# A change to a kernel

A Trainium2 kernel in raw Bass. Each change is traced through the code before it is run; then its result is given, and at the end why.

## The inputs

From the reference program:

~~~python
D_MODEL = 1024
BATCH = 1
SEQ = 256
DEPTH = 4
N_MIXERS = 3
EPS = 1e-6
SB_HEAD_DIM = 64
SB_HEADS = D_MODEL // SB_HEAD_DIM
Q_BLOCK = 128
CHUNK = 128
SG_WIDTH = D_MODEL
SG_GROUPS = 8
SG_HEAD_DIM = SG_WIDTH // SG_GROUPS
SSM_GROUP = 16
SSM_GROUPS = D_MODEL // SSM_GROUP
SSM_STATE = 64
DT_MIN = 1e-3
DT_MAX = 1e-1
D_FF = 2816
CONV_K = 3
N_A = (DEPTH + 2) // 3
N_B = (DEPTH + 1) // 3
N_C = DEPTH // 3
DEPTH_2 = 1
GRID_W = 64
CTX_LEN = 256
ROPE_THETA = 10000.0
V_HEAD_DIM = 128
QK_NOPE_DIM = 128
QK_ROPE_DIM = 64
Q_LORA_RANK = 256
KV_LORA_RANK = 256
MLA_HEADS = D_MODEL // (2 * V_HEAD_DIM)
MLA_WIDTH = MLA_HEADS * V_HEAD_DIM
QK_HEAD_DIM = QK_NOPE_DIM + QK_ROPE_DIM
HGRN_KEY_DIM = 128
HGRN_VAL_DIM = 128
HGRN_HEADS = D_MODEL // (2 * HGRN_VAL_DIM)
HGRN_WIDTH = HGRN_HEADS * HGRN_KEY_DIM
CHUNK_2 = 64
MIX_WIDTH = MLA_WIDTH + HGRN_HEADS * HGRN_VAL_DIM
IN_COLS = sum(IN_SIZES)
D_FF_2 = -(-8 * D_MODEL // (3 * 256)) * 256
_drawn_inputs = setup_inputs
def setup_inputs(seed=0):
    out = dict(first_inputs(seed))
    for name, value in second_inputs(seed + 1).items():
        if name != "x":
            out[name + "_2"] = value
    return out
def setup_inputs(seed=0):
    import zlib
    import numpy as np
    out = dict(_drawn_inputs(seed))
    spreads = {}
    factors = {'sg_norm_g': 2.915,
     'ssm_lam_re': 8.0,
     'ssm_log_dt': 2.725,
     'ssm_b_re': 3.581,
     'ssm_b_im': 3.573,
     'ssm_c_re': 3.613,
     'ssm_c_im': 3.474,
     'ffn_conv_b': 4.426,
     'ctx_2': 4.007,
     'g_norm_mix_2': 3.686,
     'g_norm_ffn_2': 3.736,
     'g_q_norm_2': 8.0,
     'w_uq_2': 2.977,
     'g_kv_norm_2': 8.0,
     'lb_fwd_2': 7.446,
     'lb_bwd_2': 8.0,
     'g_hgrn_norm_2': 8.0}
    for name, (base, spread) in spreads.items():
        noise = np.random.default_rng([zlib.crc32(name.encode()), seed]).standard_normal(out[name].shape)
        drawn = base * np.exp(spread * noise) if base else spread * noise
        out[name] = __import__('jax').numpy.asarray(drawn.astype(out[name].dtype))
    for name, factor in factors.items():
        out[name] = (out[name] * factor).astype(out[name].dtype)
    return out
~~~

## The kernel

This version passes the check below. Parts that the changes do not touch are left out, as marked.

~~~python
from contextlib import ExitStack
import numpy as np
import concourse.bass as bass
from concourse import mybir
F32 = mybir.dt.float32
R32 = mybir.dt.float32r
BF16 = mybir.dt.bfloat16
ALU = mybir.AluOpType
ACT = mybir.ActivationFunctionType
AX = mybir.AxisListType
P = 128
T = 256
D = 1024
KT = D // P
# ... lines 15 to 39 left out
def step5(s):
    return s % 2, s // 2
def quarters(d):
    first, second, whole = slice(0, CH // 2), slice(CH // 2, CH), slice(0, CH)
    return ((first, whole), (second, second)) if d == 0 else ((first, first), (second, whole))
def vector_columns():
    at, n = {}, 0
    for name, k in (("norm_g", 4 * 2 * KT), ("final_norm_g", KT), ("sg_norm_g", KT), ("ssm_d", KT),
# ... lines 48 to 55 left out
GAINS = VC["sg_norm_g"]
CI, CNU, CNO, CON, CMK, CTR, CRT, CTB, CRO = 0, 128, 256, 384, 512, 640, 768, 832, 896
NCST = 960
QHEADS = 4
NOPE, ROPE = 128, 64
CH = 64
# ... lines 62 to 67 stand in the diff
        self.s = 0
        self.pp = 0
        self.norm = 0
        self.op = 0
        self.up = 0
        self.hid = 0
# ... lines 74 to 79 left out
def program(nc, wst, mst, crow, vec, cst, xin, sgw, sgb, sbc, ctxin, ropes, out):
    with ExitStack() as ctx:
# ... lines 82 to 88 left out
        XH = sb("XH", [P, KT, 2 * T], R32)
        XL = sb("XL", [P, KT, 2 * T], R32)
# ... lines 91 to 93 left out
        AR = sb("AR", [P, 20480])
        VEC = sb("VEC", [P, NVEC])
        CST = sb("CST", [P, NCST])
# ... lines 97 to 101 left out
        SM = sb("SM", [P, 512])
        PS = ctx.enter_context(nc.psum_tensor("PS", [P, 8, 512], F32))
        def ar(off, *shape):
            n = int(np.prod(shape))
            v = AR[:, off:off + n]
# ... lines 107 to 111 left out
        ident, negU, negones, ones = (CST[:, o:o + P] for o in (CI, CNU, CNO, CON))
        tril = CST[:, CTR:CTR + P]
        rt = CST[:, CRT:CRT + 64]
        def vcol(name, i):
            return VEC[:, VC[name] + i:VC[name] + i + 1]
        SCP = SM[:, 256:512].rearrange("p (k s) -> p k s", s=32)
        MROW = AR[:, 2048:2560]
        CROW = AR[:, 0:D]
        CSS, CRMS, CINV = (AR[:, 1840 + 2 * i:1842 + 2 * i] for i in range(3))
        ML = AR[:, 2048:4096], AR[:, 4096:6144]
        UA = ar(0, 2, 2, T)
        DG = AR[:, 1024:1280]
# ... lines 124 to 129 left out
        RSTX = AR[:, 1280:1536]
        B0 = 6144
        XN = ar(B0, KT, T)
        RMSC, RCOL = SM[:, 248:250], SM[:, 250:252]
        QK = ar(B0, 2 * KT, T)
        V = ar(B0 + 4096, 2, D)
        ZC = ar(B0 + 6144, 2, 768)
        EX = ar(B0 + 7680, 2, 768)
        LN = ar(B0 + 9216, 2, 768)
        SP = ar(B0 + 10752, 2, 768)
        WB = ar(B0 + 12288, 2, 768)
        GV = ar(B0, 2, D)
        GU = ar(B0 + 2048, KT, T)
        GS = ar(B0 + 4096, KT, T)
        GW = ar(B0 + 6144, 8, P)
        GB = ar(B0 + 7168, 8, P)
        GJ = ar(B0 + 8192, 2, D)
        TC = ar(B0 + 12288, 32, 64)
        TS = ar(B0 + 10240, 32, 64)
        MG = ar(B0 + 4096, 32, 64)
        U5 = ar(B0 + 6144, KT, T)
        CRE = ar(B0 + 8192, 32, 32)
        CIM = ar(B0 + 9216, 32, 32)
        BX = [[ar(B0 + 2048 * (1 - ph) + 1024 * ri, KT, P) for ri in range(2)] for ph in range(2)]
        C2RE, C2IM = ar(4096, 32, 32), ar(5120, 32, 32)
        C2D = [ar(B0 + 7168 + 512 * i, 32, 16) for i in range(2)]
        SBC = ar(B0 + 2048, 32, 64)
# ... lines 157 to 159 left out
        XB = [[ar(o + 1024 * ri, 32, 32) for ri in range(2)] for o in (B0, 4096)]
        X1T = ar(0, 32, 32)
        BT = ar(B0 + 6656, 32, 16)
        W5 = [[AR[:, 2048 * a + 512 * i:2048 * a + 512 * i + 512] for i in range(4)] for a in range(2)]
        def s5(i):
            return AR[:, B0 + 6144 + 32 * i:B0 + 6176 + 32 * i]
# ... lines 166 to 171 left out
        AR64, AI64, JRE, JIM, JA, JB, JC, JD = (SM[:, 32 * i:32 * i + 32] for i in range(8))
# ... lines 173 to 192 left out
        RT = [AR[0:64, MW + 2560:MW + 3584], AR[0:64, 4096:5120]]
        CB = [ar(o, 4, T) for o in (16384, 2048)]
        CA1 = [ar(o, 4, T) for o in (17408, 8192)]
        W1, W2, W3 = AR[:, 3072:4096], AR[:, 4096:5120], AR[:, 18432:19456]
# ... lines 197 to 206 left out
        EL = [SM[:, 80 + 16 * d:96 + 16 * d].rearrange("p (h c) -> p h c", c=4) for d in range(2)]
        names = ["const_in", "vec_in", "x_in", "sg_in", "s5_in", "w_hi", "w_lo", "w_used", "pp_taken",
                 "sq_ready", "norm_sum", "rms_ready", "rstd_ready", "xn_ready", "op_hi", "op_lo", "conv0",
                 "conv1", "silu_ready", "hid_ready", "hh_ready", "hl_ready", "x_in2", "gain_in", "square", "square_sum", "col_sum", "rmsc_ready",
                 "rcol_ready", "diag_ready", "row_sum", "rstd_row", "conv2", "gu_ready", "y_out", "acc_taken", "acc_ready", "setup",
                 "zc_ready", "ex_ready", "ln_ready", "sp_ready", "wb_ready", "sc_ready", "c_ready", "o_ready",
# ... lines 213 to 221 stand in the diff
                 "d1_ready", "e1_ready", "e2_ready", "qk_ready", "kwt", "kwt_out", "s0_sum", "s_ready",
                 "at_sum", "kd_sum", "at_out", "kd_out", "su_sum", "h_out", "h_sq", "h_sum", "h_rms", "h_y"]
        S = {n: sem(n) for n in names}
        w_loaded = [sem(f"w_loaded{i}") for i in range(RING)]
        block = ctx.enter_context(nc.Block())
        @block.sync
        def _(sp):
# ... lines 229 to 257 left out
            def late(n):
# ... lines 259 to 264 left out
                elif n > 9 or n < 8:
                    sp.wait_ge(S["ml_used"], n - 1)
# ... lines 267 to 287 left out
        def _(act):
# ... lines 289 to 307 left out
            def rms():
                act.wait_ge(S["norm_sum"], t.norm + 1)
                act.activation(RMS, PS[:, 6, 0:T], ACT.Sqrt, bias=vcol("eps", 0), scale=1.0 / D)\
                    .then_inc(S["rms_ready"], 1)
                t.norm += 1
            def context_high(p):
                if p > 3:
                    return
                for k in (2 * p, 2 * p + 1):
                    act.wait_ge(S["xn_ready"], t.xn + 1)
                    t.xn += 1
                    act.activation(XH[:, k, T:2 * T], XN[:, k, :], ACT.Identity, bias=MODV[:, k, 1:2])\
                        .then_inc(S["op_hi"], 1)
            def norm(shift=None, at=0):
                rms()
                for k in range(KT):
                    act.wait_ge(S["xn_ready"], t.xn + 1)
                    t.xn += 1
                    if shift is None:
                        act.activation(XH[:, k, at:at + T], XN[:, k, :], ACT.Copy).then_inc(S["op_hi"], 1)
                    else:
                        sh = MODV[:, shift[0] + k, shift[1]:shift[1] + 1]
                        act.activation(XH[:, k, at:at + T], XN[:, k, :], ACT.Identity, bias=sh)\
                            .then_inc(S["op_hi"], 1)
                t.op += KT
            def fresh(i, ready):
                for mp in range(4):
                    ready(mp)
                    for k in (2 * mp, 2 * mp + 1):
                        act.activation(XH[:, k, 0:T], XT[:, k, :], ACT.Identity, scale=vcol("norm_g", i * KT + k))\
                            .then_inc(S["op_hi"], 1)
# ... lines 339 to 341 left out
            def scales():
                ahead(t.u)
                act.wait_ge(S["col_sum"], t.free + 1)
                act.activation(RMSC, PS[:, 6, 0:2], ACT.Sqrt, bias=vcol("eps", 0), scale=1.0 / D)\
                    .then_inc(S["rmsc_ready"], 1)
                t.free += 1
                if t.free == 8:
                    act.wait_ge(S["ml_used"], 9)
                    act.activation(CRMS, CSS, ACT.Sqrt, bias=vcol("eps", 0), scale=1.0 / D).then_inc(S["ctx_rms"], 1)
# ... lines 351 to 433 left out
            def silu_row(n):
                act.wait_ge(S["c_in"], 16 * n)
                act.activation(CROW, CROW, ACT.Silu).then_inc(S["c_row"], 1)
            def attention(i):
# ... lines 438 to 457 left out
                for p in range(10):
# ... lines 459 to 469 left out
                    if p >= 2:
                        act.wait_ge(S["o_ready"], n0 + p - 1)
                        act.activation(XH[:, p - 2, T:2 * T], PS[:, 6 + p % 2, 0:T], ACT.Copy)\
                            .then_inc(S["op_hi"], 1)
# ... lines 474 to 476 left out
            def gating(i):
                scales()
                act.wait_ge(S["rcol_ready"], t.free)
                for n in range(4):
                    ahead(t.u)
                    used(t.u)
                    for c in range(2):
                        a = act.activation(GV[:, c, 256 * n:256 * n + 256], PS[:, 4 + t.pp % 2, c * T:(c + 1) * T],
                                           ACT.Gelu_apprx_tanh, scale=RCOL[:, c:c + 1])
# ... lines 486 to 489 left out
                act.activation(SM[:, 2:4], SM[:, 0:2], ACT.Sqrt, bias=vcol("eps", 0), scale=1.0 / D)\
                    .then_inc(S["grms_ready"], 1)
                for n in range(4):
# ... lines 493 to 495 left out
                    act.activation(gu, gu, ACT.Gelu_apprx_tanh).then_inc(S["gu_ready"], 1)
                    t.u += 1
                    t.pp += 1
                for n in range(4):
                    act.wait_ge(S["gy_ready"], n + 1)
                    act.activation(XH[:, 2 * n:2 * n + 2, T:2 * T], GU[:, 2 * n:2 * n + 2, :], ACT.Copy)\
                        .then_inc(S["op_hi"], 1)
# ... lines 503 to 523 left out
            def state_space(i):
# ... lines 525 to 528 left out
                    t.pp += 1
                    if n == 1:
                        turned(0)
                act.wait_ge(S["s5_k0"], 1)
                turned(1)
                act.activation(K0T, PS[:, 7, 0:256].rearrange("p (k n) -> p k n", n=32), ACT.Copy)\
                    .then_inc(S["s5_b"], 1)
# ... lines 536 to 544 stand in the diff
                        ahead(t.u)
                t.op += 4
                def ready(mp):
                    for j in (2 * mp, 2 * mp + 1):
                        ahead(t.u)
                        used(t.u)
                        act.activation(SG[:, j % 2, :], PS[:, 4 + t.pp % 2, T:2 * T], ACT.Sigmoid)\
# ... lines 552 to 557 left out
            def last_mixer():
                def wide(n):
                    return 4 + 2 * (n % 2)
                def taken(dst, src, **kw):
                    act.activation(dst, src, ACT.Copy, **kw).then_inc(S["wide_taken"], 1)
# ... lines 563 to 580 left out
                act.activation(RC, PS[:, 0, :], ACT.Sqrt, bias=vcol("eps", 0), scale=1.0 / 256)\
# ... lines 582 to 619 left out
                act.activation(RQ, PS[:, 1, 0:T], ACT.Sqrt, bias=vcol("eps", 0), scale=1.0 / 256)\
# ... lines 621 to 686 left out
                for k in range(4):
                    a = act.activation(XH[:, k, 0:T], QN[:, k, :], ACT.Copy)
                a.then_inc(S["op_hi"], 1)
# ... lines 690 to 694 left out
                for b in range(2):
                    act.wait_ge(S["h_sum"], b + 1)
                    act.activation(W3[:, 512 * b:512 * b + 512], PS[:, 2 + b, :], ACT.Sqrt, bias=vcol("eps", 0),
                                   scale=1.0 / P).then_inc(S["h_rms"], 1)
                for b in range(2):
                    act.wait_ge(S["h_y"], 3 + b)
                    act.activation(XH[:, 4 + 2 * b:6 + 2 * b, 0:T],
                                   W1[:, 512 * b:512 * b + 512].rearrange("p (h t) -> p h t", h=2), ACT.Copy)\
                        .then_inc(S["op_hi"], 1)
# ... lines 704 to 714 left out
            act.dma_start(CROW, crow).then_inc(S["c_in"], 16)
# ... lines 716 to 726 left out
            act.dma_start(CROW, crow).then_inc(S["c_in"], 16)
# ... lines 728 to 739 left out
        def _(dve):
            t = Tally()
            def split_lo(s, it=None):
# ... lines 743 to 745 left out
                dve.tensor_tensor(wlo[:, r, :], raw[:, u % RING, :], whi[:, r, :].bitcast(F32), ALU.subtract)\
# ... lines 747 to 753 left out
            def low(dst, src, hi, n):
                dve.wait_ge(S["op_hi"], n)
                dve.tensor_tensor(dst, src, hi.bitcast(F32), ALU.subtract).then_inc(S["op_lo"], 1)
# ... lines 757 to 761 left out
            def norm(g, src=XT, shift=None, at=0):
                rstd()
                for k in range(KT + 1):
# ... lines 765 to 767 left out
                    if k >= 1:
                        m = k - 1
                        if shift is None:
                            low(XL[:, m, at:at + T], XN[:, m, :], XH[:, m, at:at + T], t.op + k)
                        else:
                            dve.wait_ge(S["op_hi"], t.op + k)
                            sh = MODV[:, shift[0] + m, shift[1]:shift[1] + 1]
                            dve.scalar_tensor_tensor(XL[:, m, at:at + T], XN[:, m, :], sh,
                                                     XH[:, m, at:at + T].bitcast(F32), ALU.add, ALU.subtract)\
                                .then_inc(S["op_lo"], 1)
                t.op += KT
            def fresh_low(i, k):
                dve.wait_ge(S["op_hi"], t.op + k + 1)
                dve.scalar_tensor_tensor(XL[:, k, 0:T], XT[:, k, :], vcol("norm_g", i * KT + k),
                                         XH[:, k, 0:T].bitcast(F32), ALU.mult, ALU.subtract).then_inc(S["op_lo"], 1)
            def scales():
# ... lines 784 to 787 left out
                for c in range(2):
                    ins = dve.tensor_scalar(DG[:, c * P:(c + 1) * P], ident, RCOL[:, c:c + 1], None, ALU.mult)
                ins.then_inc(S["diag_ready"], 1)
                if t.free == 7:
                    dve.wait_ge(S["ctx_rms"], 1)
                    dve.reciprocal(CINV, CRMS).then_inc(S["ctx_inv"], 1)
# ... lines 794 to 797 left out
                if t.free == 8:
                    dve.wait_ge(S["ctx_inv"], 1)
                    for c in range(2):
                        ins = dve.tensor_scalar(DG[:, c * P:(c + 1) * P], ident, CINV[:, c:c + 1], None, ALU.mult)
                    ins.then_inc(S["ctx_diag"], 1)
# ... lines 803 to 815 left out
            def modulation_rows(n, bank):
                dve.tensor_copy(MROW, PS[:, bank, :]).then_inc(S["mod_rows"], 1)
# ... lines 818 to 830 left out
            def late_rows(n):
                if n in (0, 9):
                    dve.wait_ge(S["c_row"], n // 9 + 1)
# ... lines 834 to 838 left out
                ins.then_inc(S["ml_used"], 1)
            def late_sums():
                dve.wait_ge(S["ml_used"], 17)
# ... lines 842 to 845 left out
            def context_squares(n):
# ... lines 847 to 850 left out
                ins.then_inc(S["ml_used"], 1)
            def context_operand(p):
                if p == 0:
                    dve.wait_ge(S["ctx_in"], 32)
                    dve.wait_ge(S["ctx_row"], 1)
# ... lines 856 to 859 left out
                for k in (2 * p - 2, 2 * p - 1) if p else ():
                    dve.wait_ge(S["op_hi"], t.op + k + 1)
                    dve.scalar_tensor_tensor(XL[:, k, T:2 * T], XN[:, k, :], MODV[:, k, 1:2],
                                             XH[:, k, T:2 * T].bitcast(F32), ALU.add, ALU.subtract).then_inc(S["op_lo"], 1)
# ... lines 864 to 878 left out
            def ffn(layer, conv=True, aside=None, then=None):
                u0, q0, up0, hid0 = t.u, t.pp, t.up, t.hid
                def take(j, it=None):
                    k = 0 if it is None else it
                    u = u0 + 2 + 3 * (j // 2 - 1) + j % 2 if j >= 2 else u0 + j
                    bank = PS[:, 4 + (q0 + j) % 2, :].rearrange("p (a b) -> p a b", a=2)
# ... lines 885 to 887 left out
                def up(j, it=None):
                    k = 0 if it is None else it
                    bank = PS[:, 4 + (q0 + j) % 2, :].rearrange("p (a b) -> p a b", a=2)
# ... lines 891 to 906 left out
                    else:
# ... lines 908 to 910 left out
                        dve.tensor_tensor(HID[:, j % 2, :], bank[:, 0, :], SG[:, j % 2, :], ALU.mult)\
                            .then_inc(S["pp_taken"], 1)
                def hidden(h, it=None):
                    k = 0 if it is None else it
                    dve.wait_ge(S["hh_ready"], hid0 + h + 1 + k)
                    dve.tensor_tensor(HL[:, :, :], HID, HH[:, :, :].bitcast(F32), ALU.subtract)\
# ... lines 917 to 974 left out
            def attention(i):
# ... lines 976 to 993 left out
                for p in range(10):
# ... lines 995 to 1004 left out
                    if p >= 2:
                        low(XL[:, p - 2, T:2 * T], PS[:, 6 + p % 2, 0:T], XH[:, p - 2, T:2 * T], t.op + p - 1)
# ... lines 1007 to 1009 left out
            def angles(n):
                big = 12582912.0
                if n == 0:
# ... lines 1013 to 1016 left out
                    link(dve.tensor_scalar(NN, NN, big, None, ALU.subtract))
                    link(dve.tensor_tensor(PH, PH, NN, ALU.subtract))
                    link(dve.tensor_scalar(COS1, PH, 0.25, None, ALU.add))
                    link(dve.tensor_scalar(NN, COS1, big, None, ALU.add))
                    link(dve.scalar_tensor_tensor(COS1, NN, big, COS1, ALU.subtract, ALU.subtract))
                    link(dve.tensor_scalar(PH2, PH, 2.0, None, ALU.mult))
                    link(dve.tensor_scalar(NN, PH2, big, None, ALU.add))
                    link(dve.tensor_scalar(NN, NN, big, None, ALU.subtract))
                    link(dve.tensor_tensor(PH2, PH2, NN, ALU.subtract))
# ... lines 1026 to 1031 left out
                else:
                    dve.scalar_tensor_tensor((TS, TC)[n // 2], PHN, big, PHT, ALU.subtract, ALU.subtract)\
                        .then_inc(S["s5_angle"], 1)
                    dve.wait_ge(S["s5_angle"], n // 2 + 1)
            def gating(i):
# ... lines 1037 to 1058 left out
                for g in range(8):
                    if g % 2 == 0:
                        dve.wait_ge(S["mix_ready"], g // 2 + 1)
                    dve.scalar_tensor_tensor(
                        GS[:, g, :].rearrange("p (c t) -> p c t", c=2),
                        PS[:, g // 2, (g % 2) * T:(g % 2 + 1) * T].rearrange("p (c t) -> p c t", c=2),
                        vcol("sg_norm_g", g), GB[:, g, :].unsqueeze(1).broadcast_to([P, 2, P]),
                        ALU.mult, ALU.add).then_inc(S["gs_ready"], 1)
                for n in range(4):
# ... lines 1068 to 1074 left out
                    if n >= 1:
                        m = 2 * n - 2
                        low(XL[:, m:m + 2, T:2 * T], GU[:, m:m + 2, :], XH[:, m:m + 2, T:2 * T], t.op + n)
                low(XL[:, 6:8, T:2 * T], GU[:, 6:8, :], XH[:, 6:8, T:2 * T], t.op + 4)
# ... lines 1079 to 1085 left out
            def state_space(i):
                scales()
                dve.wait_ge(S["s5_set"], 1)
                dve.tensor_copy(AR64, AER)
                link(dve.tensor_copy(AI64, AEI))
                for n in range(4):
# ... lines 1092 to 1094 left out
                    scaled(U5[:, 2 * n:2 * n + 2, :])
# ... lines 1096 to 1098 left out
                def tables(s):
                    _, qd = step5(s)
                    return (AR[:, B0 + o + 512 * qd:B0 + o + 512 * qd + 512] for o in (12288, 10240, 4096))
                def pairs(v):
                    return v.rearrange("p (k q b) -> p k q b", k=2, q=4)
                def products(s):
                    wk = W5[s % 2]
                    tc, ts, _ = tables(s)
                    dve.wait_ge(S["bu_ready"], s // 2 + 1)
                    if s >= 2:
                        dve.wait_ge(S["y5_ready"], s - 1)
                    tok = slice(64 * (s % 2), 64 * (s % 2) + 64)
                    re, im = (PS[:, 0:4, o:o + 256].rearrange("p q (k t) -> p k q t", t=128)[:, :, :, tok] for o in (0, 256))
                    dve.tensor_tensor(pairs(wk[0]), re, pairs(tc), ALU.mult)
                    dve.tensor_tensor(pairs(wk[1]), im, pairs(ts), ALU.mult)
                    dve.tensor_tensor(pairs(wk[2]), im, pairs(tc), ALU.mult)
                    dve.tensor_tensor(pairs(wk[3]), re, pairs(ts), ALU.mult).then_inc(S["bu_mult"], 1)
                    dve.wait_ge(S["bu_mult"], s + 1)
                    dve.tensor_tensor(wk[0], wk[0], wk[1], ALU.add)
                    dve.tensor_tensor(wk[2], wk[2], wk[3], ALU.subtract).then_inc(S["v_ready"], 1)
                    dve.wait_ge(S["v_ready"], s + 1)
                def scans(s):
                    wk = W5[s % 2]
                    tc, ts, mg = tables(s)
                    c, qd = step5(s)
                    c8 = slice(8 * qd, 8 * qd + 8)
                    if c:
                        dve.wait_ge(S["jump"], 2 * qd + 2)
                        for v, j in ((wk[0], JRE), (wk[2], JIM)):
                            v0 = v.rearrange("p (a b) -> p a b", b=64)[:, :, 0]
                            ins = dve.tensor_tensor(v0, v0, j[:, c8], ALU.add)
                        link(ins)
                    dve.tensor_tensor_scan(wk[1], mg, wk[0], 0.0, ALU.mult, ALU.add)
# ... lines 1132 to 1167 stand in the diff
                t.op += 4
                ahead(t.u)
                for j in range(KT):
                    ahead(t.u)
                    if j == 1:
                        modulated(0, 7)
# ... lines 1174 to 1187 left out
            def last_mixer():
                raw_lb = VEC[:, VC["lb_fwd"]:VC["lb_fwd"] + 16].rearrange("p (d h r) -> p d h r", d=2, h=4)
                link(dve.tensor_tensor(LBM, raw_lb[:, :, :, 0], raw_lb[:, :, :, 1], ALU.max))
                link(dve.tensor_tensor(LBD[:, :, :, 0], raw_lb[:, :, :, 0], LBM, ALU.subtract))
                dve.tensor_tensor(LBD[:, :, :, 1], raw_lb[:, :, :, 1], LBM, ALU.subtract).then_inc(S["lb_d"], 1)
# ... lines 1193 to 1200 left out
                for i, (c, r, g) in enumerate(((CKV, RC, "g_kv"), (CQ, RQ, "g_q"))):
# ... lines 1202 to 1206 left out
                    for k in range(2):
                        dve.scalar_tensor_tensor(c[:, k, :], c[:, k, :], vcol(g, k), r, ALU.mult, ALU.mult)\
# ... lines 1209 to 1230 left out
                def context_sums(d, part):
# ... lines 1232 to 1244 left out
                    if part == 1:
                        dve.tensor_tensor(RS[d], RS[d], GL[d][:, 1], ALU.subtract).then_inc(S["scan_r"], 1)
# ... lines 1247 to 1257 left out
                def differences(d):
                    b = CB[d].rearrange("p h (c t) -> p (h c) t", t=CH)
                    mid, end = (CH // 2, 0) if d else (CH // 2 - 1, CH - 1)
                    for tt, at in ((GL[d][:, 1], mid), (GL[d][:, 0], end)):
                        ins = dve.tensor_tensor(tt.rearrange("p h (c t) -> p (h c) t", t=CH), b,
                                                b[:, :, at:at + 1].broadcast_to([P, 16, CH]), ALU.subtract)
# ... lines 1264 to 1339 left out
                for i in range(4):
                    for d in range(2):
                        c = 3 - i if d else i
                        r = slice(64 * (c % 2), 64 * (c % 2) + 64)
# ... lines 1344 to 1346 left out
                        for rows, cols in quarters(d):
                            rr = slice(r.start + rows.start, r.start + rows.stop)
# ... lines 1349 to 1358 left out
                    for d in range(2):
                        c = 3 - i if d else i
                        r = slice(64 * (c % 2), 64 * (c % 2) + 64)
# ... lines 1362 to 1374 left out
                dve.wait_ge(S["op_hi"], t.op + 1)
                for k in range(4):
                    ins = dve.tensor_tensor(XL[:, k, 0:T], QN[:, k, :], XH[:, k, 0:T].bitcast(F32), ALU.subtract)
                ins.then_inc(S["op_lo"], 1)
                dve.wait_ge(S["hg_ready"], 1)
                hg = HG.rearrange("p h t -> p (h t)")
                for b in range(2):
                    dve.wait_ge(S["h_sq"], b + 1)
                    dve.scalar_tensor_tensor(W1[:, 512 * b:512 * b + 512], PS[:, b, :], vcol("g_on", 0),
                                             hg[:, 512 * b:512 * b + 512], ALU.mult, ALU.mult)\
                        .then_inc(S["h_y"], 1)
                for b in range(2):
                    c = slice(512 * b, 512 * b + 512)
# ... lines 1388 to 1391 left out
                for b in range(2):
                    dve.wait_ge(S["h_y"], 3 + b)
                    low(XL[:, 4 + 2 * b:6 + 2 * b, 0:T],
                        W1[:, 512 * b:512 * b + 512].rearrange("p (h t) -> p h t", h=2),
                        XH[:, 4 + 2 * b:6 + 2 * b, 0:T], t.op + 2 + b)
# ... lines 1397 to 1409 left out
            dve.tensor_copy(IDB[:, :], ident).then_inc(S["setup"], 1)
# ... lines 1411 to 1440 left out
        def _(pe):
# ... lines 1442 to 1471 left out
            def operand(first, k, per=1):
                if first and k % per == 0:
                    pe.wait_ge(S["op_lo"], t.op + k // per + 1)
# ... lines 1475 to 1499 left out
            def scale_sums(unit, m, k):
# ... lines 1501 to 1514 left out
                if (unit, m, k, t.free) == (1, 1, 5, 8):
                    pe.wait_ge(S["ctx_diag"], 1)
                    for c in range(2):
                        mm = pe.matmul(PS[:, 6, c * P:(c + 1) * P], ones, DG[:, c * P:(c + 1) * P], start=True, stop=True)
                    mm.then_inc(S["ctx_row"], 1)
# ... lines 1520 to 1586 left out
            def attention():
# ... lines 1588 to 1594 left out
                kw = dict(skip_group_check=True)
                for p in range(10):
# ... lines 1597 to 1621 left out
                    if p >= 2:
                        h = p - 2
                        pe.wait_ge(S["wb_ready"], n0 + h + 1)
                        if h >= 2:
                            pe.wait_ge(S["op_lo"], t.op + h - 1)
# ... lines 1627 to 1653 left out
            def last_mixer():
# ... lines 1655 to 1731 left out
                def item(i):
                    if i < 8:
                        h, q = i // 2, slice((i % 2) * P, (i % 2 + 1) * P)
# ... lines 1735 to 1742 left out
                    if 1 <= i < 9:
# ... lines 1744 to 1747 left out
                        for k in range(4):
                            mm = pe.transpose(PS[:, 2, k * P:(k + 1) * P], PB[:, j % 2, k * P:(k + 1) * P], ident)
# ... lines 1750 to 1775 left out
                for d in range(2):
                    pe.wait_ge(S["kw_ready"], d + 1)
                    for blk in range(2):
                        for h in range(4):
                            mm = pe.transpose(PS[:, 2 * d + blk, h * P:(h + 1) * P],
                                              GK[d][:, 1, h, blk * P:(blk + 1) * P], ident)
# ... lines 1782 to 1794 left out
                kw = dict(skip_group_check=True)
                for b in range(2):
                    pe.matmul(PS[:, b, :], ZB[:, 0:P], ZB[:, :], start=True, stop=False, **kw)
                for i in range(4):
                    for d in range(2):
                        c = 3 - i if d else i
                        r = slice(64 * (c % 2), 64 * (c % 2) + 64)
                        tok = slice(CH * c, CH * c + CH)
                        if i == 0:
                            pe.wait_ge(S["qk_ready"], 2)
                        for h in range(4):
                            for rows, cols in quarters(d):
                                key = slice(tok.start + rows.start, tok.start + rows.stop)
                                query = slice(tok.start + cols.start, tok.start + cols.stop)
# ... lines 1809 to 1815 left out
                    for d in range(2):
                        c = 3 - i if d else i
                        r = slice(64 * (c % 2), 64 * (c % 2) + 64)
                        tok = slice(CH * c, CH * c + CH)
                        if i < 3:
                            for h in range(4):
                                mm = pe.matmul(PS[r, 4 + d, h * P:(h + 1) * P], KD[d][:, h, tok], ident,
                                               start=True, stop=True)
                            mm.then_inc(S["kd_sum"], 1)
                    for d in range(2):
                        c = 3 - i if d else i
                        r = slice(64 * (c % 2), 64 * (c % 2) + 64)
                        tok = slice(CH * c, CH * c + CH)
# ... lines 1829 to 1831 left out
                        for h in range(4):
                            o = PS[:, h // 2, (h % 2) * T + CH * c:(h % 2) * T + CH * c + CH]
                            pe.matmul(o, ST[:, d, h, :], EQ[d][:, h, tok], start=False, stop=False, **kw)
                            mm = pe.matmul(o, HV[:, c // 2, h * P:(h + 1) * P], ATS[:, d, c % 2, h * CH:(h + 1) * CH],
                                           start=False, stop=(i == 3), **kw)
# ... lines 1837 to 1848 left out
                pe.wait_ge(S["op_lo"], t.op + 1)
                for part in range(2):
                    for n in range(2):
                        b = 4 + (t.pp + n) % 2
                        slot = unit_ready(t.u + n)
                        if part == 0:
                            pe.matmul(PS[:, b, :], ZB[:, 0:P], ZB[:, :], start=True, stop=False, **kw)
                        for k in range(4 * part, 4 * part + 4):
                            if part and n == 0 and k % 2 == 0:
                                pe.wait_ge(S["op_lo"], t.op + k // 2)
                            for m in range(2):
                                mm = product(PS[:, b, m * T:(m + 1) * T], w(slot, k * 256 + m * P, k * 256 + m * P + P),
                                             x(k), False, k == KT - 1, **kw)
# ... lines 1862 to 1872 left out
            def turn(ph):
# ... lines 1874 to 1879 left out
                for ri, xb in enumerate(XB[ph]):
                    for k in range(KT):
                        mm = pe.matmul(PS[:, 2 * ri + k // 4, (k % 4) * P:(k % 4 + 1) * P],
                                       xb[:, 4 * k:4 * k + 4, :].rearrange("p q n -> p (q n)"), ident,
# ... lines 1884 to 1892 left out
            def state_space():
# ... lines 1894 to 1904 left out
                def inputs(b):
                    if b:
                        pe.wait_ge(S["bu_mult"], 2 * b)
                    for kk in range(2):
                        k = 2 * b + kk
                        for ri in range(2):
                            o = 256 * ri + 128 * kk
                            for ph in range(2):
                                for q in range(4):
                                    rows = slice(32 * q, 32 * q + 32)
                                    mm = pe.matmul(PS[:, q, o:o + 128], BX[1 - ph][ri][rows, k, :], U5[rows, k, ph:T:2],
                                                   start=(ph == 0), stop=(ph == 1), skip_group_check=True)
                    mm.then_inc(S["bu_ready"], 1)
                def outputs(s):
                    c, b = step5(s)
                    wk = W5[s % 2]
                    bank = PS[:, 4 + b % 2, :]
# ... lines 1922 to 1934 stand in the diff
                    for kk in range(2):
                        for i, (cm, cn, x5) in enumerate(((CRE, C2RE, 0), (CRE, C2RE, 2), (CIM, C2IM, 1), (CIM, C2IM, 3))):
                            for own in (True, False):
                                for q in range(4):
                                    pos = 4 * kk + q
                                    o = kk * T + (P + 64 * c if own else 64 * c + 1)
                                    w = 64 if own else n
                                    mm = pe.matmul(bank[32 * q:32 * q + 32, o:o + w], (cm if own else cn)[:, 8 * b + pos, :],
                                                   wk[x5][:, 64 * pos:64 * pos + w], start=False, stop=(i == 3), **kw)
                    mm.then_inc(S["y5_ready"], 1)
# ... lines 1945 to 1947 left out
                for s in range(8):
# ... lines 1949 to 1951 left out
                    outputs(s)
# ... lines 1953 to 1973 left out
        def _(pool):
# ... lines 1975 to 1979 left out
            def discretize():
# ... lines 1981 to 2002 left out
                link(pool.memset(AR[:, B0 + 8192:B0 + 10240], 0.0))
                bre, bim, cre, cim = (SBC[:, :, 16 * i:16 * i + 16] for i in range(4))
                for g in range(2):
                    r = slice(64 * g, 64 * g + 64)
                    h = slice(16 * g, 16 * g + 16)
# ... lines 2008 to 2014 left out
                def complex_product(o, i, x, y):
# ... lines 2016 to 2018 left out
                    link(pool.tensor_tensor(o0, T0, T1, ALU.subtract))
# ... lines 2020 to 2030 left out
                link(pool.tensor_tensor(T0, T1, T0, ALU.subtract))
                link(pool.tensor_tensor(CFI, T0, DEN, ALU.mult))
                halves = [(slice(64 * g, 64 * g + 64), slice(16 * g, 16 * g + 16)) for g in range(2)]
                link(pool.memset(AR[:, B0:B0 + 2048], 0.0))
                for xb, (c0, v0), (c1, v1), op in ((XB[0][0], (CFR, bre), (CFI, bim), ALU.subtract),
# ... lines 2036 to 2043 left out
                for o, c0, c1, op in ((C2D[0], ARE, AIM, ALU.subtract), (C2D[1], AIM, ARE, ALU.add)):
# ... lines 2045 to 2047 left out
                    if op == ALU.subtract:
# ... lines 2049 to 2051 left out
            def first_inputs():
# ... lines 2053 to 2056 left out
                for y, (c0, c1), op in ((y0, (ARE, AIM), ALU.subtract), (y1, (AIM, ARE), ALU.add)):
# ... lines 2058 to 2060 left out
                    if op == ALU.subtract:
# ... lines 2062 to 2064 left out
            def shifted_outputs():
                pool.wait_ge(S["s5_turned"], 2)
                link(pool.memset(AR[:, 4096:6144], 0.0))
                for g in range(2):
                    r = slice(64 * g, 64 * g + 64)
                    h = slice(16 * g, 16 * g + 16)
# ... lines 2071 to 2075 left out
                    ins = pool.tensor_tensor(SQ[:, 0:2, :], SQ[:, 0:2, :], SQ[:, 2 * mp:2 * mp + 2, :], ALU.add)
                    if mp < 3:
                        link(ins)
                ins.then_inc(S["square_sum"], 1)
            for n in range(4):
                square_sums(n)
            discretize()
# ... lines 2083 to 2094 stand in the diff
    k, n = w.shape
    return w.reshape(k // P, P, n // 256, 256).transpose(2, 1, 0, 3).reshape(n // 256, P, -1)
def unit_ffn(w_a, w_g, w_down):
    both = np.stack([w_a.reshape(D, FT, P), w_g.reshape(D, FT, P)], axis=2).reshape(D, FT * 2 * P)
    up, down = unit_pairs(both), w_down.reshape(FT // 2, 2, P, D).transpose(0, 2, 1, 3).reshape(FT // 2, P, -1)
    order = [up[0:2]]
    for h in range(1, FT // 2):
# ... lines 2102 to 2105 left out
def kernel(**inputs):
# ... lines 2107 to 2140 left out
    vec = _np.concatenate([
        fm(a["norm_g"].reshape(-1)), fm(a["final_norm_g"]), fm(a["sg_norm_g"][0]), fm(a["ssm_d"][0]), taps,
# ... lines 2143 to 2185 left out
~~~

## The check

Each version is built for the chip and then run in the instruction-level simulator with its race detector on. The run must end, and the outputs must be finite and agree with the reference within bounds. A version can fail by a data race, a semaphore race, a deadlock, NaN or inf, wrong values, a read of memory that it has not written, or a refusal by the build. The simulator fills memory that was never written with NaN and refuses most reads of bytes that still belong to an earlier tile. The race detector takes semaphore waits and drains, with what follows from them, as order. Queue order serves between TensorE's matmuls and transposes, except in the row-tile case below; on another engine it does not order a compute instruction's write after an earlier compute instruction's read, whatever the distance. It also counts as data races, when nothing orders them, two engines on one PSUM bank and 32-partition quadrant, reads included; two matmuls from different row tiles of one tiling mode into one bank and quadrant; and two Pool instructions in which different Q7 cores both read or both write the same 16 partitions, the cores being counted from each operand's start partition. A wait on an engine's compute instruction covers its earlier compute instructions. Most reads of SBUF or PSUM bytes last written under another tensor's name are refused, padding included.

## Change 1, to the kernel above

~~~diff
--- before.py
+++ after.py
@@ -62,6 +62,7 @@
 IN0 = STARTS[13]
 RAW_USED = (IN0 + 6, IN0 + 7)
 ITEMS, OUT0 = IN0 + 8, IN0 + 14
+OP5 = 6 * KT + 4
 class Tally:
     def __init__(self):
         self.u = 0
@@ -213,9 +214,9 @@
                  "gss_ready", "grms_ready", "grstd_ready", "gvn_ready", "mix_ready", "gs_ready", "gtril",
                  "gy_ready", "glu_sig", "glu_mul", "link", "s5_step", "s5_dt", "s5_den", "s5_bt", "s5_set", "s5_c2", "s5_k0",
                  "s5_angle", "s5_table", "s5_xb", "s5_turned", "s5_b", "bu_ready", "bu_mult",
-                 "v_ready", "scan_ready", "rot_ready", "x5_ready", "jump", "jump_parts", "y5_ready", "y5_sum",
+                 "v_ready", "scan_ready", "rot_ready", "x5_ready", "jump", "jump_parts", "y5_ready",
                  "gelu5", "silu_c", "scp_nil", "mod_rows", "mod_sum", "mod_vec", "ctx_in", "mod_gain",
-                 "c_in", "c_row", "ctx_rms", "ctx_inv", "ctx_diag", "ctx_row", "ml_in0", "ml_in1", "ml_used",
+                 "c_in", "c_row", "u5_skip", "ctx_rms", "ctx_inv", "ctx_diag", "ctx_row", "ml_in0", "ml_in1", "ml_used",
                  "normed", "wide_taken", "csq", "csum", "crms", "crinv", "cnormed", "kv_part", "q_out", "rot",
                  "roped", "mla_s", "mla_mx", "mla_p", "mla_pn", "mla_t", "mla_pt", "mla_o", "mla_om", "lb_d",
                  "lb_e", "hg_ready", "sig_ready", "f_ready", "lf_ready", "scan_r", "exp_r", "kw_ready",
@@ -536,9 +537,11 @@
                 silu_c(1)
                 t.u += MODS[0][1]
                 for b in range(4):
-                    act.wait_ge(S["y5_sum"], b + 1)
+                    act.wait_ge(S["y5_ready"], 2 * b + 2)
                     y = U5[:, 2 * b:2 * b + 2, :]
-                    act.activation(y, y, ACT.Gelu_apprx_tanh).then_inc(S["gelu5"], 1)
+                    act.activation(y.rearrange("p k (c e) -> p k c e", e=2),
+                                   PS[:, 4 + b % 2, :].rearrange("p (k e c) -> p k c e", k=2, e=2), ACT.Gelu_apprx_tanh)\
+                        .then_inc(S["gelu5"], 1)
                     act.wait_ge(S["gelu5"], b + 1)
                     act.activation(XH[:, 2 * b:2 * b + 2, T:2 * T], y, ACT.Copy).then_inc(S["op_hi"], 1)
                     if b == 2:
@@ -1132,36 +1135,18 @@
                     dve.tensor_tensor_scan(wk[3], mg, wk[2], 0.0, ALU.mult, ALU.add)\
                         .then_inc(S["scan_ready"], 1)
                     dve.wait_ge(S["scan_ready"], s + 1)
-                    if c == 0:
-                        zr, zi = (v.rearrange("p (a b) -> p a b", b=64)[:, :, 63] for v in (wk[1], wk[3]))
-                        for o, x, y in ((JA, AR64, zr), (JB, AI64, zi), (JC, AR64, zi), (JD, AI64, zr)):
-                            ins = dve.tensor_tensor(o[:, c8], x[:, c8], y, ALU.mult)
-                        ins.then_inc(S["jump_parts"], 1)
                     dve.tensor_tensor(wk[0], wk[1], tc, ALU.mult)
                     dve.scalar_tensor_tensor(wk[2], wk[3], -1.0, ts, ALU.mult, ALU.mult)\
                         .then_inc(S["rot_ready"], 1)
-                    if c == 0:
-                        dve.wait_ge(S["jump_parts"], qd + 1)
-                        dve.tensor_tensor(JRE[:, c8], JA[:, c8], JB[:, c8], ALU.subtract).then_inc(S["jump"], 1)
-                        dve.tensor_tensor(JIM[:, c8], JC[:, c8], JD[:, c8], ALU.add).then_inc(S["jump"], 1)
-                def outputs(b):
-                    dve.wait_ge(S["y5_ready"], 2 * b + 2)
-                    for kk in range(2):
-                        u5 = U5[:, 2 * b + kk, :].rearrange("p (c e) -> p c e", e=2)
-                        y5 = PS[:, 4 + b % 2, kk * T:(kk + 1) * T].rearrange("p (e c) -> p c e", e=2)
-                        ins = dve.scalar_tensor_tensor(u5, u5, vcol("ssm_d", 2 * b + kk), y5, ALU.mult, ALU.add)
-                    ins.then_inc(S["y5_sum"], 1)
                 def lows(b):
+                    dve.wait_ge(S["op_lo"], t.op + b)
                     low(XL[:, 2 * b:2 * b + 2, T:2 * T], U5[:, 2 * b:2 * b + 2, :], XH[:, 2 * b:2 * b + 2, T:2 * T],
                         t.op + b + 1)
                 for s in range(8):
                     products(s)
                     scans(s)
-                    if s >= 2:
-                        (lows if s % 2 else outputs)(s // 2 - 1)
                 split_lo(t.s)
                 t.s += 1
-                outputs(3)
                 dve.wait_ge(S["w_used"], sum(MODS[0]))
                 modulation_rows(0, 7)
                 lows(3)
@@ -1922,13 +1907,18 @@
                     kw = dict(skip_group_check=True)
                     if c == 0:
                         if b >= 2:
-                            pe.wait_ge(S["y5_sum"], b - 1)
+                            pe.wait_ge(S["gelu5"], b - 1)
                         pe.matmul(bank, ZB[:, 0:P], ZB[:, :], start=True, stop=False, **kw)
                         for kk in range(2):
                             for q in range(4):
                                 r = slice(32 * q, 32 * q + 32)
                                 pe.matmul(bank[r, kk * T:kk * T + P], K0T[r, 2 * b + kk, :], U5[r, 2 * b + kk, 0:T:2],
                                           start=False, stop=False, **kw)
+                    if c:
+                        pe.wait_ge(S["u5_skip"], b + 1)
+                        for kk in range(2):
+                            pe.matmul(bank[:, kk * T:(kk + 1) * T], ident,
+                                      U5[:, 2 * b + kk, :].rearrange("p (c e) -> p e c", e=2), start=False, stop=False, **kw)
                     pe.wait_ge(S["rot_ready"], s + 1)
                     pe.wait_ge(S["x5_ready"], s + 1)
                     n = 64 - c
@@ -2083,12 +2073,36 @@
             square_sums(4)
             first_inputs()
             shifted_outputs()
-            for s in range(8):
-                (c, qd), wk = step5(s), W5[s % 2]
-                tc, ts = (AR[:, B0 + o + 512 * qd:B0 + o + 512 * qd + 512] for o in (12288, 10240))
-                pool.wait_ge(S["rot_ready"], s + 1)
-                pool.tensor_tensor(wk[1], wk[1], ts, ALU.mult)
-                pool.tensor_tensor(wk[3], wk[3], tc, ALU.mult).then_inc(S["x5_ready"], 1)
+            def turns():
+                for s in range(8):
+                    (c, qd), wk = step5(s), W5[s % 2]
+                    c8 = slice(8 * qd, 8 * qd + 8)
+                    tc, ts = (AR[:, B0 + o + 512 * qd:B0 + o + 512 * qd + 512] for o in (12288, 10240))
+                    if c == 0:
+                        pool.wait_ge(S["scan_ready"], s + 1)
+                        zr, zi = (v.rearrange("p (a b) -> p a b", b=64)[:, :, 63] for v in (wk[1], wk[3]))
+                        for o, x, y in ((JA, AR64, zr), (JB, AI64, zi), (JC, AR64, zi), (JD, AI64, zr)):
+                            ins = pool.tensor_tensor(o[:, c8], x[:, c8], y, ALU.mult)
+                        ins.then_inc(S["jump_parts"], 1)
+                        pool.wait_ge(S["jump_parts"], qd + 1)
+                        pool.tensor_tensor(JRE[:, c8], JA[:, c8], JB[:, c8], ALU.subtract).then_inc(S["jump"], 1)
+                        pool.tensor_tensor(JIM[:, c8], JC[:, c8], JD[:, c8], ALU.add).then_inc(S["jump"], 1)
+                    pool.wait_ge(S["rot_ready"], s + 1)
+                    pool.tensor_tensor(wk[1], wk[1], ts, ALU.mult)
+                    pool.tensor_tensor(wk[3], wk[3], tc, ALU.mult).then_inc(S["x5_ready"], 1)
+                    b = s // 2
+                    if s % 2 == 0 and s:
+                        pool.wait_ge(S["op_hi"], OP5 + b)
+                        k = slice(2 * b - 2, 2 * b)
+                        pool.tensor_tensor(XL[:, k, T:2 * T], U5[:, k, :], XH[:, k, T:2 * T].bitcast(F32), ALU.subtract)\
+                            .then_inc(S["op_lo"], 1)
+                    if s % 2 == 0:
+                        pool.wait_ge(S["y5_ready"], s + 1)
+                        for kk in range(2):
+                            u5 = U5[:, 2 * b + kk, :]
+                            ins = pool.tensor_scalar(u5, u5, vcol("ssm_d", 2 * b + kk), None, ALU.mult)
+                        ins.then_inc(S["u5_skip"], 1)
+            turns()
             for n in range(5, 8):
                 square_sums(n)
 def unit_pairs(w, pairs=None):
~~~

### Trace

Step 1. The diff, hunk by hunk.
- `OP5 = 6 * KT + 4` = 52, a module constant.
- Semaphore `y5_sum` goes and `u5_skip` comes.
- ACT: the gelu waits `y5_ready` 2b+2, reads PSUM bank 4+b%2 and writes `U5`.
- DVE: the jump products, `outputs(b)` and three of four `lows` calls go; `lows` gains a wait on `op_lo`.
- PE: the bank reuse wait becomes `gelu5`; for c=1 a wait on `u5_skip` and two `ident` matmuls from `U5` are added.
- Pool: `turns()` holds the jump, the x5 products, the low parts of groups 0 to 2 and the in-place scaling of `U5` by `ssm_d`.

Step 2. Arithmetic of the skip. Before, y = u·d + PSUM. Now Pool scales `U5` in place, PE adds identity times the scaled U, and ACT applies gelu to the bank. In the bank, column kk·256 + e·128 + c holds token 2c+e: the old read was "p (e c) -> p c e". The moving operand "p (c e) -> p e c" gives that order, 2·128 = 256 columns. ACT reads "p (k e c) -> p k c e" with 2·2·128 = 512 and writes k, c, e. Input and output are both [128,2,128,2]. The values agree.

Step 3. Does anything still need unscaled `U5` after the scaling? Readers are `inputs(b)`, on k = 2b and 2b+1, and the K0T matmuls in `outputs(2b)`. Pool waits `y5_ready` s+1 with s = 2b, raised by the last matmul of `outputs(2b)`. That matmul needs `rot_ready` 2b+1, behind `products(2b)`, which waits `bu_ready` b+1 from `inputs(b)`. For b=0 this is `y5_ready` 1, for b=3 it is 7. K0T is applied only at c=0, over all 128 even columns, so c=1 uses nothing unscaled. Closed by that wait.

Step 4. Order of `U5` afterwards. Pool raises `u5_skip` b+1 on the second scaling, which covers the first. PE waits for it, reads, and raises `y5_ready` 2b+2; ACT waits for that before writing y. Pool's low of group b-1 waits `op_hi` 52+b, raised by the `XH` copy that itself waited `gelu5`. `ssm_d` in `VEC` is loaded long before, and DVE's signals reach Pool through `scan_ready`.

Step 5. Is 52 the right base? By the printed tallies, `norm` and `fresh` raise `op_hi` eight times, attention eight (p = 2..9), gating four. Attention mixer 8+8, its FFN norm 8, gating 8+4, its FFN norm 8, state-space operand 8: 52. The context operand also raises it, but its scales carry t.free 8, after four layers of two. So group b-1 makes 52+b. The FFN's exact calls are left out, but the sum fits.

Step 6. `op_lo` has two incrementing engines. DVE reaches 52; Pool's 53 follows `scan_ready` and `y5_ready`, behind DVE's earlier increments. Pool makes 53, 54, 55 at s = 2, 4, 6. DVE's `lows(3)` waits `t.op + 3` = 55, then `op_hi` 56, and makes 56. All increments are in one chain, and PE's waits meet one order only. `XL` columns T:2T were last read by PE for gating, earlier in PE order than the outputs Pool waits on.

Step 7. Jump on Pool. At c=0 it waits `scan_ready` s+1, reads column 63 of `wk[1]` and `wk[3]`, writes JA to JD, raises `jump_parts`, waits qd+1, then writes JRE and JIM. DVE at c=1 waits `jump` 2qd+2: 2, 4, 6, 8. Could the in-place write of `wk[1]` race with Pool's own read of column 63? The wait on `jump_parts` covers all four reads before that write, and `rot_ready` covers DVE's reads. AR64 and AI64 were written by DVE before the scan. JD at qd=3 is SM 248:256, over `RMSC` and `RCOL`; the state-space uses of those precede the scans on DVE, and the next ACT write of `RMSC` is after ACT's `y5_ready` waits. All operands cover 128 partitions, so Q7 cores keep to their own rows.

Step 8. Deadlock walk.
- s=0: DVE scans; Pool does the jump, x5 and waits `y5_ready` 1; PE gives it; Pool raises `u5_skip` 1.
- s=1: DVE needs `jump` 2, already given; Pool x5; PE needs `u5_skip` 1, then makes `y5_ready` 2; ACT gelu 0 makes `op_hi` 53.
- s=2: DVE needs `y5_ready` 1; Pool waits `op_hi` 53, low 0, then `y5_ready` 3, `u5_skip` 2.
- s=4: PE waits `gelu5` 1; Pool waits `op_hi` 54.
- s=6: PE waits `gelu5` 2; Pool needs `op_hi` 55, which ACT raises at b=2 before its `ahead(t.u)`; then `u5_skip` 4.
- s=7: PE finishes; DVE leaves the loop and waits 55, already made.

ACT must reach b=0 before PE can do `outputs(3)`. The body of `silu_c(1)` is left out; the old DVE needed that same gelu at s=3, so only a wait on something PE sends after `outputs(3)` would matter, and none is printed.

Step 9. Bank order. Only PE writes and ACT reads banks 4 and 5 here; Pool takes no PSUM operand, which it may not have. Bank 4 at b=2 waits `gelu5` 1, bank 5 at b=3 waits 2. The open question is what follows `outputs(7)`: the old DVE read preceded `modulation_rows`, while ACT's gelu 3 on bank 5 no longer does. The following GLU units go to 4 + t.pp%2. Bank 4's gelu 2 is already done, by `op_hi` 55 before `u5_skip` 4. If t.pp is even, the first unit takes bank 4 and contracts over all eight k, meeting `op_lo` 56 through `operand(first, k, per)`; that follows `op_hi` 56 and so gelu 3. The printed counts (4 per unit group, 8 in gating) are even; the PE lines of the GLU are left out, so this stays the main doubt.

Step 10. Legality. The `ident` matmul is fp32 by fp32 as with K0T, 256 columns inside one bank, start=False onto a bank opened by the full-width `ZB` matmul, so the `has_written` bits are set and it accumulates, as the Trainium skill's PSUM page states. It spans the full array, not a row tile of K0T's 32-row mode. ACT reading PSUM and writing SBUF is allowed. Pool's tensor ops with SBUF operands and a [P,1] scalar are ordinary. Its write to R32 `XL` is the operation DVE had; no page forbids it. No printed line uses `y5_sum` now.

Step 11. Weighing. The riskiest new access is ACT's read of bank 5 at b=3 against PE's next units, closed by `op_lo` 56 under an even t.pp. Everything else is closed by explicit waits. The forecast is a pass, with a data race on bank 5 as the leading alternative.

Verdict before the run: it passes the check (chance of passing: 78 in 100).

### Result

The version failed with a data race.

~~~text
RaceCondition: Single-core race (core 0)
WRITE(AR) without proper synchronization with prior op WRITE(AR) which is DVE instruction #679, but this WRITE is only synchronized with DVE instructions through #678.
Prior Instruction I-3112 : DVE TensorTensor wait:S[scan_ready]>=8 out=[dt.float32@AR_set+2048:[[20480, 128], [1, 512]]] in=[dt.float32@AR_set+2560:[[20480, 128], [1, 512]], dt.float32@AR_set+19968:[[20480, 128], [1, 512]]] op=AluOpType.mult 
Current Instruction I-3117 : DVE TensorCopy wait:S[w_used]>=106 out=[dt.float32@AR_set+2048:[[20480, 128], [1, 512]]] in=[dt.float32@PS_set+3584:[[4096, 128], [1, 512]]]  update:S[mod_rows]++1
~~~

## Trying a fix

The message names two DVE writes of AR columns 2048:2560 with no order between them. The current one, I-3117, is the copy of bank 7 into `MROW` by `modulation_rows(0, 7)`, waiting `w_used` 106. The prior one, #679, is `wk[0] = wk[1] * tc` at s=7: `W5[1][0]` starts at 2048, `wk[1]` at 2560, and `tc` at 6144+12288+1536 = 19968. DVE has waited only for `scan_ready` 8, hence #678. Removing `outputs(3)` also removed its wait for `y5_ready` 8. PE raises that after waiting `rot_ready` 8, carried by the instruction behind #679, and after its matmuls have read `wk[0]`. A repair must cover both the write and those PE reads. Waiting `rot_ready` alone would leave the reads open, so `y5_ready` 8 is awaited. Earlier reuses of `W5` keep the wait in `products`.

~~~diff
--- before.py
+++ after.py
@@ -1148,4 +1148,5 @@
                 split_lo(t.s)
                 t.s += 1
+                dve.wait_ge(S["y5_ready"], 8)
                 dve.wait_ge(S["w_used"], sum(MODS[0]))
                 modulation_rows(0, 7)
~~~

`y5_ready` 8 follows `rot_ready` 8, `x5_ready` 8 and the last PE reads of `wk`, so the `MROW` copy comes after every use of those columns. PE needs nothing from DVE past s=7 to raise it, and the old code waited for it at this point, so a deadlock is unlikely. The remaining risk is a fault hidden behind this one, chiefly PE's next units against the gelu read of bank 5. The expectation is a pass. Chance of passing: 83 in 100.

The patched version passed the check.

The pass confirms that awaiting `y5_ready` 8 before the copy removes the reported race and brings no deadlock; the patched version was not run on a chip. The patch cures the fault and keeps the moved work on Pool and ACT. The copy of `modulation_rows(0, 7)` again comes after PE's `outputs(7)`, as it did before the change; it may not overlap them, since it writes columns that they read. The forecast's "PE needs nothing from DVE past s=7" rests partly on left-out PE lines.

## Why change 1 failed

The deciding rule is the check's: only semaphore waits and drains, with what follows from them, order two DVE writes. Before the change the wait inside `outputs(3)` protected the shared columns, both for DVE's own write and for PE's reads.

A chip is likely harmed too. If `w_used` 106 followed PE's `rot_ready` 8 wait, the earlier write would be covered; the message says it is not, so PE's s=7 reads of `wk[0]` are unordered against the copy as well, and the modulation rows could replace an operand still to be read. That pair is inferred from the code, and chip behaviour is not run.

The trace in hindsight. Step 9 came nearest: "the old DVE read preceded `modulation_rows`". It saw that the removed `outputs(3)` had held that call back, but asked only about PSUM bank 5, never what the call writes in SBUF. Step 8 had already skipped the call: "DVE leaves the loop and waits 55". In the code DVE first runs `split_lo`, waits `w_used` and executes `modulation_rows(0, 7)`; the wait for 55 stands inside `lows(3)`, after it. So step 11's "Everything else is closed by explicit waits" was false.

Two printed lines showed it: `MROW = AR[:, 2048:2560]` and the definition of `W5`, whose set a=1 begins at 2048. The doubt over bank 5 was not reported; the patched version adds a wait on DVE only, leaves ACT's read of that bank as it was, and passed.

To carry over. When work moves off an engine and takes a semaphore wait with it, list the later reads and writes on that engine, and the signals it raises, that relied on the wait. Compare the byte ranges, through every alias of the arena, with what the lost wait had covered, including other engines' reads, and check whether another wait still covers them.
